# A change to a kernel

A Trainium2 kernel in Tile for eight cores. Each change is traced through the code before it is run; then its result is given, and at the end why.

## The inputs

From the reference program:

~~~python
D_MODEL = 1024
BATCH = 1
SEQ = 2048
DEPTH = 1
DEC_BATCH = 1
DEC_SEQ = 512
PAST_LEN = 128
N_MIXERS = 4
D_FF = 4 * D_MODEL
EPS = 1e-6
POOL_WINDOWS = (2, 4, 8, 16)
N_POOL_GROUPS = len(POOL_WINDOWS)
POOL_GROUP = D_MODEL // N_POOL_GROUPS
CONV_WIDTH = 31
SGU_WIDTH = D_MODEL
SGU_HEADS = 4
SGU_HEAD_DIM = SGU_WIDTH // SGU_HEADS
SGU_CHUNK = 128
FNET_GROUPS = 4
FNET_GROUP = D_MODEL // FNET_GROUPS
N_POOL_LAYERS = (DEPTH - 0 + N_MIXERS - 1) // N_MIXERS
N_CONV_LAYERS = (DEPTH - 1 + N_MIXERS - 1) // N_MIXERS
N_SGU_LAYERS = (DEPTH - 2 + N_MIXERS - 1) // N_MIXERS
N_FNET_LAYERS = (DEPTH - 3 + N_MIXERS - 1) // N_MIXERS
kernel_name = "interleaved_pool_conv_sgu_fourier_encoder"
_drawn_inputs = setup_float32
def setup_float32(seed: int = 0) -> dict:
    key = jax.random.key(0)
    ks = jax.random.split(key, 32)
    D = D_MODEL
    def nrm(k, shape, scale):
        return jax.random.normal(k, shape, jnp.float32) * scale
    def gain(k, shape):
        return 1.0 + 0.05 * jax.random.normal(k, shape, jnp.float32)
    return {
        "x_prompt": nrm(ks[0], (BATCH, SEQ, D), 1.0),
        "x_sample": nrm(ks[1], (DEC_BATCH, DEC_SEQ, D), 1.0),
        "norm_mix_g": gain(ks[2], (DEPTH, D)),
        "norm_mlp_g": gain(ks[3], (DEPTH, D)),
        "w_up": nrm(ks[4], (DEPTH, D, D_FF), D ** -0.5),
        "w_down": nrm(ks[5], (DEPTH, D_FF, D), D_FF ** -0.5),
        "final_norm_g": gain(ks[6], (D,)),
        "pool_w": nrm(ks[7], (N_POOL_LAYERS, N_POOL_GROUPS, POOL_GROUP, POOL_GROUP), POOL_GROUP ** -0.5),
        "pool_scale": gain(ks[8], (N_POOL_LAYERS, D)),
        "conv_w_in": nrm(ks[9], (N_CONV_LAYERS, D, 2 * D), D ** -0.5),
        "conv_b_in": nrm(ks[10], (N_CONV_LAYERS, 2 * D), 0.02),
        "conv_dw": nrm(ks[11], (N_CONV_LAYERS, CONV_WIDTH, D), CONV_WIDTH ** -0.5),
        "conv_dw_b": nrm(ks[12], (N_CONV_LAYERS, D), 0.02),
        "conv_ln_g": gain(ks[13], (N_CONV_LAYERS, D)),
        "conv_ln_b": nrm(ks[14], (N_CONV_LAYERS, D), 0.02),
        "conv_w_out": nrm(ks[15], (N_CONV_LAYERS, D, D), D ** -0.5),
        "conv_b_out": nrm(ks[16], (N_CONV_LAYERS, D), 0.02),
        "sgu_w_in": nrm(ks[17], (N_SGU_LAYERS, D, 2 * SGU_WIDTH), D ** -0.5),
        "sgu_b_in": nrm(ks[18], (N_SGU_LAYERS, 2 * SGU_WIDTH), 0.02),
        "sgu_ln_g": gain(ks[19], (N_SGU_LAYERS, SGU_WIDTH)),
        "sgu_ln_b": nrm(ks[20], (N_SGU_LAYERS, SGU_WIDTH), 0.02),
        "sgu_ws": nrm(ks[21], (N_SGU_LAYERS, SGU_HEADS, SGU_CHUNK, SGU_CHUNK), SGU_CHUNK ** -0.5),
        "sgu_bs": gain(ks[22], (N_SGU_LAYERS, SGU_HEADS, SGU_CHUNK)),
        "sgu_w_out": nrm(ks[23], (N_SGU_LAYERS, SGU_WIDTH, D), SGU_WIDTH ** -0.5),
        "sgu_b_out": nrm(ks[24], (N_SGU_LAYERS, D), 0.02),
        "fnet_w_out": nrm(ks[25], (N_FNET_LAYERS, D, D), D ** -0.5),
        "fnet_b_out": nrm(ks[26], (N_FNET_LAYERS, D), 0.02),
    }
def setup_float32(seed=0):
    import zlib
    import numpy as np
    out = dict(_drawn_inputs(seed))
    spreads = {}
    factors = {}
    for name, (base, spread) in spreads.items():
        noise = np.random.default_rng([zlib.crc32(name.encode()), seed]).standard_normal(out[name].shape)
        drawn = base * np.exp(spread * noise) if base else spread * noise
        out[name] = __import__('jax').numpy.asarray(drawn.astype(out[name].dtype))
    for name, factor in factors.items():
        out[name] = (out[name] * factor).astype(out[name].dtype)
    return out
def setup_inputs():
    return {k: jnp.asarray(v).astype(jnp.bfloat16) for k, v in setup_float32(0).items()}
~~~

## The kernel

This version passes the check below.

~~~python
from contextlib import ExitStack
import ml_dtypes
import numpy as np
import concourse.bass as bass
from concourse import mybir
from concourse.libnrt import PhysicalAddress, get_dma_mask_from_physical, physical_to_logical_core_id
D = 1024
F = 4096
S_P = 2048
S_S = 512
NP_ = 256
NS_ = 64
NT = NP_ + NS_
WINS = (2, 4, 8, 16)
EPS = 1e-6
KT = D // 128
FT = F // 128
DS = D // 2 + 1
ROWS = (128, 128, 112)
REACH = (((0, 136, 0),), ((120, 256, 0),), ((0, 8, 0), (248, 320, 8)))
WID = (136, 136, 80)
PITCH = (144, 144, 80)
BOFF = (0, 4 * PITCH[0], 4 * (PITCH[0] + PITCH[1]))
NBAND = 4 * sum(PITCH)
TOEP = 144
NSTAT = 4 * TOEP
NEND = 4 * WID[2] + NS_
def input_shard_spec():
    return {}
def _rank0_of(arm):
    first = arm.logical - arm.logical % 8
    for k in range(128):
        if physical_to_logical_core_id(k, arm.node_id_4) == first:
            return PhysicalAddress.from_phys(k, node_id=arm.node_id_4)
    raise AssertionError(first)
def _inside(g, t, lo, hi, win):
    a, b = np.maximum(t - win // 2, lo), np.minimum(t + win // 2, hi)
    return (g >= a) & (g < b), b - a
def _table():
    r, t = np.arange(128)[:, None], np.arange(TOEP)[None] - 8
    stat = [_inside(r, t, -999, 999, win)[0] / win - (r == t) for win in WINS]
    ends = np.zeros((8, ROWS[2], NEND), np.float32)
    for pid in range(8):
        own = 256 * pid
        rows_s = min(max(64 * pid - 8, 0), S_S - 80) + np.arange(80)[:, None]
        rows_p = np.concatenate([max(own - 8, 0) + np.arange(16), min(own + 248, S_P - 16) + np.arange(16)])[:, None]
        cols_s = 64 * pid + np.arange(64)[None]
        cols_p = own + np.concatenate([np.arange(8), 248 + np.arange(8)])[None]
        mine = (rows_p >= own) & (rows_p < own + 256)
        for w, win in enumerate(WINS):
            o = w * WID[2]
            full, cnt = _inside(rows_s, cols_s, 0, S_S, win)
            ends[pid, :80, o + 16:o + 80] = full / cnt - (rows_s == cols_s)
            full, cnt = _inside(rows_p, cols_p, 0, S_P, win)
            ends[pid, 80:, o:o + 16] = full / cnt - mine * _inside(rows_p, cols_p, -9999, 9999, win)[0] / win
        ends[pid, :80, 4 * WID[2]:] = rows_s == cols_s
    return np.concatenate(stat, 1).astype(ml_dtypes.bfloat16), ends.astype(ml_dtypes.bfloat16)
def kernel(tc, ins, outs):
    nc = tc.nc
    bf, f32 = mybir.dt.bfloat16, mybir.dt.float32
    AF, OP = mybir.ActivationFunctionType, mybir.AluOpType
    ENG = mybir.EngineType
    ts = bass.ts
    stat_np, ends_np = _table()
    stat_t = nc.inline_tensor(stat_np, name="band_table")
    ends_t = nc.inline_tensor(ends_np, name="ends_table")
    x_p, x_s = ins["x_prompt"][0], ins["x_sample"][0]
    w_up = ins["w_up"][0].rearrange("(k p) f -> p k f", p=128)
    w_dn = ins["w_down"][0].rearrange("(k p) d -> p k d", p=128)
    pool_w = ins["pool_w"][0].rearrange("g (c p) e -> p (g c) e", p=128)
    out_p, out_s = outs[0][0], outs[1][0]
    with ExitStack() as st:
        E = st.enter_context
        c = E(tc.sbuf_pool(name="c", bufs=1))
        wup_pool = E(tc.sbuf_pool(name="wup", bufs=5))
        wk = E(tc.sbuf_pool(name="wk", bufs=3))
        ps = E(tc.psum_pool(name="ps", bufs=8))
        pro = tc.sbuf_pool(name="pro", bufs=1)
        pr = pro.__enter__()
        def bank():
            return ps.tile([128, 512], f32, name="mm")
        pw = pr.tile([128, 8, 256], bf, name="pw")
        gv = pr.tile([24, 128], bf, name="gv")
        scb = pr.tile([128, D], bf, name="scb")
        xt = [pr.tile([128, D], bf, name=f"xt{r}") for r in range(3)]
        stat = c.tile([128, NSTAT], bf, name="stat")
        ends = pr.tile([ROWS[2], NEND], bf, name="ends")
        ident = c.tile([128, 128], bf, name="ident")
        nc.gpsimd.memset(ident[:], 0.0)
        nc.gpsimd.affine_select(out=ident[:], in_=ident[:], compare_op=OP.not_equal, fill=1.0, base=0, pattern=[[-1, 128]], channel_multiplier=1)
        ident = ident[:]
        for i, n in enumerate(("norm_mix_g", "norm_mlp_g")):
            nc.gpsimd.dma_start(out=gv[8 * i:8 * i + 8], in_=ins[n][0].rearrange("(k p) -> k p", p=128))
        nc.gpsimd.dma_start(out=gv[16:24], in_=ins["final_norm_g"].rearrange("(k p) -> k p", p=128))
        for arm in tc.SwitchCoreId([ENG.SP]):
            rank = arm.logical % 8
            own, s0 = 256 * rank, min(max(64 * rank - 8, 0), S_S - 80)
            before, after = max(own - 8, 0), min(own + 248, S_P - 16)
            nc.sync.dma_start(out=xt[0][:], in_=x_p[own:own + 128, :])
            nc.sync.dma_start(out=xt[1][:], in_=x_p[own + 128:own + 256, :])
            nc.sync.dma_start(out=xt[2][0:80], in_=x_s[s0:s0 + 80, :])
            nc.sync.dma_start(out=xt[2][80:96], in_=x_p[before:before + 16, :])
            nc.sync.dma_start(out=xt[2][96:112], in_=x_p[after:after + 16, :])
            nc.sync.dma_start(out=scb[0:32, 0:512], in_=ins["pool_scale"][0:1, 0:512].to_broadcast([32, 512]))
            nc.sync.dma_start(out=stat[:], in_=stat_t[:, :])
            nc.sync.dma_start(out=ends[:], in_=ends_t[rank])
        nc.sync.dma_start(out=pw[:, 0:4], in_=pool_w[:, 0:4])
        nc.sync.dma_start(out=scb[:, 512:D], in_=ins["pool_scale"][0:1, 512:D].to_broadcast([128, 512]))
        nc.sync.dma_start(out=pw[:, 4:8], in_=pool_w[:, 4:8])
        wub = []
        wdn = c.tile([128, FT, D], bf, name="wdn")
        def load_up(b):
            t = wup_pool.tile([128, KT, 512], bf, name="wub")
            for h in range(2 if b < 3 else 1):
                ks = slice(4 * h, 4 * h + 4) if b < 3 else slice(0, KT)
                nc.sync.dma_start(out=t[:, ks], in_=w_up[:, ks, ts(b, 512)])
            wub.append(t)
        for b in range(FT // 4):
            load_up(b)
        for h in range(2):
            for b in range(4):
                nc.sync.dma_start(out=wdn[:, ts(b, 8), ts(h, 512)], in_=w_dn[:, ts(b, 8), ts(h, 512)])
        g3b = c.tile([128, D], bf, name="g3b")
        nc.sync.dma_start(out=g3b[:], in_=ins["final_norm_g"].rearrange("(o d) -> o d", o=1).to_broadcast([128, D]))
        warm = c.tile([128, 512], bf, name="warm")
        nc.vector.memset(warm[:], 1.0)
        ones = warm[:, 0:128]
        epst = c.tile([128, 1], f32, name="epst")
        nc.vector.memset(epst[:], EPS)
        ssq = pr.tile([128, 6], f32, name="ssq")
        nc.vector.memset(ssq[:], 1.0)
        rest = pr.tile([128, 3], f32, name="rest")
        rms = pr.tile([128, 4], f32, name="rms")
        nc.scalar.activation(out=rms[:, 3:4], in_=epst[:], func=AF.Sqrt)
        gcol = c.tile([128, 24], f32, name="gcol")
        pws = pr.tile([128, 8, 256], bf, name="pws")
        diag = c.tile([128, KT, 128], bf, name="diag")
        junk = pr.tile([128, D], bf, name="junk")
        junk2 = [pr.tile([128, 640], bf, name=f"junk2_{r}") for r in range(3)]
        s1 = pr.tile([128, 3], f32, name="s1")
        band = pr.tile([128, NBAND], bf, name="band")
        dT = pr.tile([128, KT, NT], bf, name="dT")
        sq2 = pr.tile([128, KT, NT], bf, name="sq2")
        pad = [c.tile([128, 128], bf, name=f"pad{i}") for i in range(4)]
        x2g = c.tile([128, KT, NT], bf, name="x2g")
        x2r = c.tile([128, KT, NT], bf, name="x2r")
        a2T = c.tile([128, FT, NT], bf, name="a2T")
        xtok = [c.tile([128, KT, 128], bf, name=f"xtok{i}") for i in range(2)]
        s2b = c.tile([128, NT], f32, name="s2b")
        rms2 = c.tile([128, NT], f32, name="rms2")
        def dve_square(r, part, a, b):
            nc.vector.scalar_tensor_tensor(out=junk2[r][0:ROWS[r], 0:b - a], in0=xt[r][0:ROWS[r], a:b], scalar=1.0,
                                           in1=xt[r][0:ROWS[r], a:b], op0=OP.mult, op1=OP.mult,
                                           accum_out=ssq[0:ROWS[r], part:part + 1])
        def act_square(r, part, a, b):
            nc.scalar.activation(out=junk[0:ROWS[r], a:b], in_=xt[r][0:ROWS[r], a:b], func=AF.Square,
                                 accum_out=ssq[0:ROWS[r], part:part + 1])
        def invert(r):
            nc.vector.reciprocal(s1[0:ROWS[r], r:r + 1], rms[0:ROWS[r], r:r + 1])
        def scale_band(r, w0, w1):
            n = ROWS[r]
            to = band[0:n, BOFF[r] + w0 * PITCH[r]:BOFF[r] + w1 * PITCH[r]]
            if r < 2:
                to = to.rearrange("p (w c) -> p w c", w=w1 - w0)[:, :, 0:WID[r]]
                fr = stat[:, w0 * TOEP:w1 * TOEP].rearrange("p (w c) -> p w c", w=w1 - w0)[:, :, 8 - 8 * r:8 - 8 * r + WID[r]]
            else:
                fr = ends[:, w0 * WID[2]:w1 * WID[2]]
            nc.vector.tensor_scalar(out=to, in0=fr, scalar1=s1[0:n, r:r + 1], scalar2=None, op0=OP.mult)
        with tc.manual_schedule(engines={ENG.PE, ENG.DVE, ENG.Activation, ENG.Pool}):
            wp = bank()
            def spin(n):
                for i in range(n):
                    nc.tensor.matmul(wp[:], lhsT=ones, rhs=warm[:], start=True, stop=True)
            for p in range(32, 128, 32):
                nc.gpsimd.tensor_copy(scb[p:p + 32, 0:512], scb[0:32, 0:512])
            def scale_pool(eng, a, n, half=None):
                cols = slice(0, 256) if half is None else ts(half, 128)
                eng.tensor_tensor(
                    out=pws[:, a:a + n, cols].rearrange("p (g c) e -> p g c e", c=2),
                    in0=pw[:, a:a + n, cols].rearrange("p (g c) e -> p g c e", c=2),
                    in1=scb[:, 128 * a:128 * (a + n)].rearrange("p (g c e) -> p g c e", g=n // 2, c=1)[:, :, :, cols].to_broadcast([128, n // 2, 2, 256 if half is None else 128]),
                    op=OP.mult)
            px, pd = {}, {}
            def place(e, homes=None, rs=(0, 1, 2)):
                if e not in px:
                    px[e] = [(0, NT, home[e] if e < 2 else bank(), 0)] if homes is None else [(0, 192, homes[0], 320), (192, NT, homes[1], 320)]
                for r in rs:
                    a, b = ((0, 128), (128, 256), (256, 320))[r]
                    for lo, hi, t, at in px[e]:
                        l, h = max(lo, a), min(hi, b)
                        if l >= h:
                            continue
                        rhs = ident[:, l - a:h - a] if r < 2 else ends[0:80, 4 * WID[2]:]
                        n = ROWS[r] if r < 2 else 80
                        nc.tensor.matmul(t[:, at + l - lo:at + h - lo], lhsT=xt[r][0:n, ts(e, 128)], rhs=rhs,
                                         start=(l == lo and e != 4), stop=False, skip_group_check=True)
            pd[5] = wp
            for k in range(2, 5):
                pd[k] = bank()
            home = [bank(), bank()]
            early = ((0, None), (1, None), (2, (pd[2], pd[3])), (3, (pd[4], pd[5])), (4, home))
            pd[0], pd[1] = bank(), bank()
            spin(6)
            for r in range(2):
                if r:
                    spin(1)
                for e, homes in early:
                    place(e, homes, (r,))
            def root(r):
                n = ROWS[r]
                nc.scalar.activation(out=rms[0:n, r:r + 1], in_=ssq[0:n, 2 * r:2 * r + 1], func=AF.Sqrt, scale=1.0 / D, bias=rest[0:n, r:r + 1])
            def share(r):
                n = ROWS[r]
                nc.vector.tensor_scalar(out=rest[0:n, r:r + 1], in0=ssq[0:n, 2 * r + 1:2 * r + 2], scalar1=1.0 / D, scalar2=EPS, op0=OP.mult, op1=OP.add)
            act_square(0, 0, 0, 512)
            dve_square(0, 1, 512, D)
            share(0)
            act_square(1, 2, 0, 448)
            dve_square(1, 3, 448, D)
            root(0)
            act_square(2, 4, 0, 608)
            dve_square(2, 5, 608, D)
            share(1)
            share(2)
            gps = pd[0][:, NT:NT + 24]
            nc.tensor.matmul(gps, lhsT=gv[:], rhs=ident[0:24, 0:24], start=True, stop=True, skip_group_check=True)
            for e, homes in early:
                place(e, homes, (2,))
            root(1)
            root(2)
            nc.scalar.activation(out=gcol[:], in_=gps, func=AF.Copy)
            invert(0)
            scale_band(0, 0, 4)
            invert(1)
            invert(2)
            scale_band(1, 0, 1)
            scale_band(2, 0, 4)
            scale_band(1, 1, 4)
            scale_pool(nc.vector, 0, 2, 0)
            scale_pool(nc.gpsimd, 0, 2, 1)
            for h in range(2):
                scale_pool(nc.gpsimd, 2, 2, h)
            for g in range(2, 4):
                scale_pool(nc.gpsimd, 2 * g, 2)
            def pooled(k, r):
                for i, (a, b, o) in enumerate(REACH[r]):
                    o += BOFF[r] + (k // 2) * PITCH[r]
                    nc.tensor.matmul(pd[k][:, a:b], lhsT=xt[r][0:ROWS[r], ts(k, 128)], rhs=band[0:ROWS[r], o:o + b - a],
                                     start=(r == 0 and k not in (2, 3, 4, 5)), stop=(r == 2 and i == 1), skip_group_check=True)
            def drain_pooled(k):
                if k % 2:
                    nc.scalar.activation(out=dT[:, k], in_=pd[k][:, 0:NT], func=AF.Copy, scale=gcol[:, k:k + 1])
                else:
                    nc.vector.tensor_scalar(out=dT[:, k], in0=pd[k][:, 0:NT], scalar1=gcol[:, k:k + 1], scalar2=None, op0=OP.mult)
            def fold(b, a):
                nc.vector.tensor_tensor(out=sq2[:, a], in0=sq2[:, a], in1=sq2[:, b], op=OP.add)
            def mix(e):
                g = e // 2
                for cc in range(2):
                    for lo, hi, t, at in px[e]:
                        nc.tensor.matmul(t[:, at:at + hi - lo], lhsT=pws[:, 2 * g + cc, ts(e % 2, 128)], rhs=dT[:, 2 * g + cc, lo:hi],
                                         start=False, stop=(cc == 1), skip_group_check=True)
            def settle(e):
                for lo, hi, t, at in px[e]:
                    nc.scalar.activation(out=x2r[:, e, lo:hi], in_=t[:, at:at + hi - lo], func=AF.Copy)
                nc.vector.tensor_scalar(out=x2g[:, e], in0=x2r[:, e], scalar1=gcol[:, 8 + e:9 + e], scalar2=None, op0=OP.mult)
                if e % 2 or e == 6:
                    nc.vector.tensor_tensor(out=sq2[:, e], in0=x2r[:, e], in1=x2r[:, e], op=OP.mult)
                else:
                    nc.gpsimd.tensor_tensor(out=sq2[:, e], in0=x2r[:, e], in1=x2r[:, e], op=OP.mult)
            for k in range(6):
                pooled(k, 0)
            for ks in ((0, 1), (2, 3, 4, 5)):
                for r in (1, 2):
                    for k in ks:
                        pooled(k, r)
                        if r == 2:
                            drain_pooled(k)
            zz = []
            def up_k(ft, k):
                b = wub[ft // 4]
                nc.tensor.matmul(zz[ft][:, 0:NT], lhsT=b[:, k, ts(ft % 4, 128)], rhs=x2g[:, k], start=(k == 0), stop=(k == KT - 1))
            def more_pooled(k):
                pd[k] = bank()
                for r in range(3):
                    pooled(k, r)
                drain_pooled(k)
            mix(0)
            mix(1)
            more_pooled(6)
            settle(0)
            settle(1)
            mix(2)
            settle(2)
            more_pooled(7)
            mix(3)
            settle(3)
            zz.append(bank())
            zz.append(bank())
            for k in range(KT):
                for ft in range(2):
                    up_k(ft, k)
                for e in {1: (4,), 2: (5,), 3: (6, 7)}.get(k, ()):
                    if e > 4:
                        place(e)
                    mix(e)
                    settle(e)
            for j in range(4, KT):
                nc.gpsimd.tensor_scalar(out=diag[:, j], in0=ident, scalar1=gcol[:, 16 + j:17 + j], scalar2=None, op0=OP.mult)
            for t in pad:
                nc.gpsimd.memset(t[:], 0.0)
            def up_evac(ft):
                t = wk.tile([128, NT], bf, name="relu")
                nc.vector.scalar_tensor_tensor(out=t[:], in0=zz[ft][:, 0:NT], scalar=0.0, in1=s2b[:], op0=OP.max, op1=OP.mult)
                nc.scalar.activation(out=a2T[:, ft], in_=t[:], func=AF.Square)
            def up(ft):
                zz.append(bank())
                for k in range(KT):
                    up_k(ft, k)
            fold(7, 6)
            fold(5, 4)
            fold(6, 4)
            fold(3, 2)
            fold(1, 0)
            fold(2, 0)
            fold(4, 0)
            up(2)
            up(3)
            q = bank()
            nc.tensor.matmul(q[:, 0:NT], lhsT=ones, rhs=sq2[:, 0], start=True, stop=True)
            nc.scalar.activation(out=rms2[:], in_=q[:, 0:NT], func=AF.Sqrt, scale=1.0 / D, bias=epst[:])
            nc.vector.reciprocal(s2b[:], rms2[:])
            for ft in range(4):
                up_evac(ft)
            blocks = [(ci, bd, bt) for ci in range(2) for bd in range(4) for bt in range(4)]
            for ft in range(4, FT):
                up(ft)
                up_evac(ft)
                for ci, bd, bt in blocks[32 * (ft - 4) // (FT - 4):32 * (ft - 3) // (FT - 4)]:
                    t0 = 128 * ci + 32 * bt
                    nc.vector.transpose(out=xtok[ci][32 * bt:32 * bt + 32, :, 32 * bd:32 * bd + 32],
                                        in_=x2r[32 * bd:32 * bd + 32, :, t0:t0 + 32])
            pro.__exit__(None, None, None)
            rvp = E(tc.sbuf_pool(name="rvp", bufs=1, reuse_waits="tile"))
            near = [rvp.tile([128, 3, D], bf, name=f"near{i}") for i in range(2)]
            far = [rvp.tile([128, 4, D], bf, name=f"far{i}") for i in range(2)]
            near.append(rvp.tile([128, 2, DS], f32, name="near2"))
            far.append(rvp.tile([128, 2, DS], f32, name="far2"))
            os_near = rvp.tile([128, 2, D], bf, name="os_near")
            os_far = rvp.tile([128, 2, D], bf, name="os_far")
            ysend = rvp.tile([64, DS], f32, name="ysend")
            ysend_y = ysend[:].bitcast(bf)
            nc.gpsimd.memset(near[2][:], 0.0)
            nc.gpsimd.memset(far[2][:], 0.0)
            shared = [t[:] for t in near + far]
            cc = E(tc.collective(replica_groups=[list(range(8))], shared_outs=shared, sems=7))
            GROUPS = (((1, 2, 3, 4, 5, 6, 7),), ((1, 2), (3, 4, 5), (6, 7)), ((1, 2), (3, 4, 5), (6, 7)))
            FIRST = (0, 1, 4)
            def slot(ci, r):
                if ci < 2:
                    return near[ci][:, r - 1] if r < 4 else far[ci][:, r - 4]
                if r < 4:
                    return near[2][64:128, 0] if r == 3 else near[2][64 * (r - 1):64 * r, 1]
                return far[2][64 * (r % 2):64 * (r % 2) + 64, (r - 4) // 2]
            def send(ci, src, a, b, first=False, last=False):
                for arm in tc.SwitchCoreId([ENG.Pool]):
                    rank = arm.logical % 8
                    if rank == 0:
                        if first:
                            cc.wait_entry_barrier(synchronizes=shared)
                        if last:
                            for g, ranks in enumerate(GROUPS[ci]):
                                cc.wait_inc(cc.sems[FIRST[ci] + g], (3 if ci == 2 else 1) * sum(16 if r < 4 else 8 for r in ranks),
                                            acquire=[near[0][:], far[0][:]] if ci == 0 else [slot(ci, r) for r in ranks])
                        continue
                    to = _rank0_of(arm)
                    dst = slot(ci, rank)[:, a:b]
                    sem = cc.sems[FIRST[ci] + [g for g, ranks in enumerate(GROUPS[ci]) if rank in ranks][0]]
                    cc.remote_dma(dst, src[:, a:b], remote_sem=sem, pid=to.pnc, routing_id=to.rid,
                                  dma_engine_mask=get_dma_mask_from_physical(arm.pa.phys, to.phys))
            def store(*pairs):
                for arm in tc.SwitchCoreId([ENG.SP]):
                    if arm.logical % 8 == 0:
                        for to, fr in pairs:
                            nc.sync.dma_start(out=to, in_=fr)
            def gather(ci, yo):
                send(ci, yo, 0, D, first=(ci == 0), last=True)
                dst = out_p.rearrange("(r c p) d -> c p r d", c=2, p=128)[ci]
                if ci == 0:
                    store((dst[:, 0], yo[:]), (dst[:, 1:4], near[0][:]), (dst[:, 4:8], far[0][:]))
                else:
                    store((dst[:, 0], yo[:]), (dst[:, 1:3], near[1][:, 0:2]), (dst[:, 3], near[1][:, 2]),
                          (dst[:, 4:6], far[1][:, 0:2]), (dst[:, 6:8], far[1][:, 2:4]))
            def down(j, c0, n, mid):
                m = bank()
                fuse = c0 == 256 and j == KT - 1
                if fuse:
                    nc.tensor.matmul(m[:, 0:n], lhsT=ident, rhs=x2r[:, j, c0:c0 + n], start=True, stop=False)
                for f in range(FT):
                    nc.tensor.matmul(m[:, 0:n], lhsT=wdn[:, f, ts(j, 128)], rhs=a2T[:, f, c0:c0 + n],
                                     start=(f == 0 and not fuse), stop=(f == FT - 1))
                    if f == 20 and mid:
                        mid()
                u = wk.tile([128, 128], bf, name="u") if n == 128 else pad[j % 2]
                sq = pad[2] if fuse else wk.tile([128, 128], bf, name="sq")
                if fuse:
                    nc.scalar.activation(out=sq[:, 0:n], in_=m[:, 0:n], func=AF.Square)
                    nc.scalar.activation(out=u[:, 0:n], in_=m[:, 0:n], func=AF.Copy)
                else:
                    nc.vector.tensor_tensor(out=u[:, 0:n], in0=m[:, 0:n], in1=x2r[:, j, c0:c0 + n], op=OP.add)
                    nc.scalar.activation(out=sq[:, 0:n], in_=u[:, 0:n], func=AF.Square)
                return u, sq
            def add_up(j, sq, acc):
                if j == 0:
                    nc.gpsimd.tensor_copy(acc[0][:, 0:64], sq[:, 0:64])
                elif j < KT - 1:
                    nc.gpsimd.tensor_tensor(out=acc[j == KT - 2][:, 0:64], in0=acc[0][:, 0:64], in1=sq[:, 0:64], op=OP.add)
            def to_rows(j, ug, bds):
                to = ysend_y[:, 0:D].rearrange("p (k d) -> p k d", d=128)
                for bd in bds:
                    for bt in range(2):
                        nc.vector.transpose(out=to[32 * bt:32 * bt + 32, j - 1:j + 1, 32 * bd:32 * bd + 32],
                                            in_=ug[32 * bd:32 * bd + 32, :, 32 * bt:32 * bt + 32])
            def post(j, u, sq, y, ss, acc):
                if j == KT - 1:
                    nc.tensor.matmul(ss[:, 0:1], lhsT=acc[1][:], rhs=ones[:, 0:1], start=True, stop=False)
                    nc.tensor.matmul(ss[:, 0:1], lhsT=sq[:], rhs=ones[:, 0:1], start=False, stop=True)
                nc.tensor.matmul(y[:, ts(j - 4, 128)], lhsT=u[:], rhs=diag[:, j], start=True, stop=True)
            def root3(n, ss):
                r3 = wk.tile([128, 1], f32, name="r3")
                nc.scalar.activation(out=r3[0:n], in_=ss[0:n, 0:1], func=AF.Sqrt, scale=1.0 / D, bias=epst[0:n])
                return r3
            z = c.tile([128, D], bf, name="z")
            zg = c.tile([128, D], bf, name="zg")
            def down_rows(ci):
                yo = c.tile([128, D], bf, name=f"yo{ci}")
                ss = wk.tile([128, 4], f32, name="ss")
                xr = xtok[ci][:].rearrange("p k d -> p (k d)")
                for h in range(2):
                    m = bank()
                    hs = ts(h, 512)
                    for f in range(FT):
                        nc.tensor.matmul(m[:], lhsT=a2T[:, f, ts(ci, 128)], rhs=wdn[:, f, hs], start=(f == 0), stop=(f == FT - 1))
                    nc.vector.tensor_tensor(out=z[:, hs], in0=m[:], in1=xr[:, hs], op=OP.add)
                    nc.scalar.activation(out=yo[:, hs], in_=z[:, hs], func=AF.Square, accum_out=ss[:, h:h + 1])
                    eng = nc.vector if h else nc.gpsimd
                    eng.tensor_tensor(out=zg[:, hs], in0=z[:, hs], in1=g3b[:, hs], op=OP.mult)
                    if h == 0:
                        nc.vector.tensor_scalar(out=ss[:, 2:3], in0=ss[:, 0:1], scalar1=1.0 / D, scalar2=EPS, op0=OP.mult, op1=OP.add)
                r3 = wk.tile([128, 1], f32, name="r3")
                nc.scalar.activation(out=r3[:], in_=ss[:, 1:2], func=AF.Sqrt, scale=1.0 / D, bias=ss[:, 2:3])
                def rest():
                    s3 = wk.tile([128, 1], f32, name="s3")
                    nc.vector.reciprocal(s3[:], r3[:])
                    nc.scalar.activation(out=yo[:, 0:512], in_=zg[:, 0:512], func=AF.Copy, scale=s3[:])
                    nc.vector.tensor_scalar(out=yo[:, 512:1024], in0=zg[:, 512:1024], scalar1=s3[:], scalar2=None, op0=OP.mult)
                    gather(ci, yo)
                return rest
            def scale_rows(eng, to, fr, h=None):
                s3 = fr[:, D // 2:DS]
                fr = fr.bitcast(bf)[:, 0:D] if h is None else fr.bitcast(bf)[:, ts(h, 512)]
                if eng is nc.scalar:
                    eng.activation(out=to, in_=fr, func=AF.Copy, scale=s3)
                else:
                    eng.tensor_scalar(out=to, in0=fr, scalar1=s3, scalar2=None, op0=OP.mult)
            def sample_post(j, y, ss):
                if j == 5:
                    nc.scalar.activation(out=ysend_y[:, 512:768], in_=y[0:64, 0:256], func=AF.Copy)
                elif j == 6:
                    nc.scalar.activation(out=ysend_y[:, 768:896], in_=y[0:64, 256:384], func=AF.Copy)
                    send(2, ysend, 256, 448)
                elif j == 7:
                    r3 = root3(64, ss)
                    nc.vector.tensor_copy(ysend_y[:, 896:D], y[0:64, 384:512])
                    nc.vector.reciprocal(ysend[:, D // 2:DS], r3[0:64])
                    send(2, ysend, 448, DS, last=True)
                    dst = out_s.rearrange("(s q) d -> q s d", q=128)
                    scale_rows(nc.vector, os_near[0:64, 0], ysend[:])
                    for h in range(2):
                        scale_rows(nc.vector, os_near[:, 1, ts(h, 512)], near[2][:, 1], h)
                    scale_rows(nc.scalar, os_near[64:128, 0], near[2][64:128, 0])
                    for h in range(2):
                        scale_rows(nc.vector, os_far[:, h], far[2][:, h])
                    store((out_s[0:64], os_near[0:64, 0]), (out_s[64:192, 0:512], os_near[:, 1, 0:512]),
                          (out_s[64:192, 512:D], os_near[:, 1, 512:D]), (dst[:, 2], os_far[:, 0]),
                          (out_s[192:256], os_near[64:128, 0]), (dst[:, 3], os_far[:, 1]))
            down_rows(0)()
            later = [down_rows(1)]
            pend = None
            y = bank()
            ss = bank()
            acc = (wk.tile([128, 128], f32, name="acc"), pad[3])
            ug = ready = None
            for j in range(KT):
                u, sq = down(j, 256, 64, pend)
                pend = None
                while later:
                    later.pop()()
                add_up(j, sq, acc)
                if ready:
                    to_rows(*ready)
                    ready = None
                    if j == 4:
                        send(2, ysend, 0, 256)
                if j < 4:
                    if j % 2 == 0:
                        ug = wk.tile([128, 2, 64], bf, name="ug")
                    nc.scalar.activation(out=ug[:, j % 2], in_=u[:, 0:64], func=AF.Copy, scale=gcol[:, 16 + j:17 + j])
                    if j % 2:
                        ready = (j, ug, range(4))
                    continue
                def pend(a=(j, u, sq, y, ss, acc)):
                    post(*a)
                    sample_post(a[0], y, ss)
            pend()
~~~

## The check

Each version is built for the chip and then run in the instruction-level simulator with its race detector on. The run must end, and the outputs must be finite and agree with the reference within bounds. A version can fail by a data race, a semaphore race, a deadlock, NaN or inf, wrong values, a read of memory that it has not written, or a refusal by the build. The simulator fills memory that was never written with NaN and refuses most reads of bytes that still belong to an earlier tile. Tile gives a tile its slot at its first write; tiles of one tag take their slots in the order in which the code first writes them, while other ready work may be reordered; a deadlock over slots is found when the kernel is built.

## Change 1, to the kernel above

~~~diff
--- before.py
+++ after.py
@@ -468,7 +468,7 @@
                     nc.scalar.activation(out=ysend_y[:, 512:768], in_=y[0:64, 0:256], func=AF.Copy)
                 elif j == 6:
                     nc.scalar.activation(out=ysend_y[:, 768:896], in_=y[0:64, 256:384], func=AF.Copy)
-                    send(2, ysend, 256, 448)
+                    send(2, ysend, 0, 448)
                 elif j == 7:
                     r3 = root3(64, ss)
                     nc.vector.tensor_copy(ysend_y[:, 896:D], y[0:64, 384:512])
@@ -500,8 +500,6 @@
                 if ready:
                     to_rows(*ready)
                     ready = None
-                    if j == 4:
-                        send(2, ysend, 0, 256)
                 if j < 4:
                     if j % 2 == 0:
                         ug = wk.tile([128, 2, 64], bf, name="ug")
~~~

### Trace

1. The diff, in order.
   - Hunk 1, `sample_post`, branch `j == 6`: `send(2, ysend, 256, 448)` becomes `send(2, ysend, 0, 448)`. It touches `ysend` [64, 513] f32, the slots of `near[2]` and `far[2]`, and `cc.sems[4..6]`.
   - Hunk 2, main loop: `if j == 4: send(2, ysend, 0, 256)` goes. It touches the same buffers and semaphores, and removes one remote DMA per sending rank.

2. Who writes `ysend` columns 0:448 f32, which are bf16 columns 0:896 of `ysend_y`, before the send at j == 6? `to_rows` is called with `ready = (1, ug, range(4))` in trip j = 2 and fills blocks 0 and 1, bf16 0:256. In trip j = 4 it is called with (3, ...) and fills 256:512. `sample_post(5)` copies 512:768, and `sample_post(6)` copies 768:896 one line before the send. Every transpose covers bt 0 and 1 (64 rows) and bd 0..3 (128 columns). The whole range is therefore written first, and Tile orders the read behind those writes. No unwritten read here.

3. Is the wider DMA legal in shape? `slot(2, rank)` is a 64-partition slice of `near[2]` or `far[2]`, each [128, 2, 513]. The slice `[:, 0:448]` against `src[:, 0:448]` is 64 x 448 on both sides. The two sends 0:448 and 448:513 tile the row without overlap or gap. The data side of the change is complete.

4. Does the missing send at j == 4 take a needed entry barrier with it? `first` is true only for `ci == 0`, in `gather(0, yo)`, so the removed call held no `cc.wait_entry_barrier`. On rank 0 the removed call went through `if rank == 0`, found `first` and `last` false, and reached `continue`. Nothing was waited for there.

5. How many increments arrive on `cc.sems[4..6]`? Each call of `send` on a rank other than 0 issues one `cc.remote_dma(..., remote_sem=sem, ...)`. For `ci == 2` the calls are now j == 6 and j == 7: two DMAs per rank, where there were three (j == 4, 6, 7).

6. What does rank 0 ask for? The `last=True` call at j == 7 runs `cc.wait_inc(cc.sems[FIRST[ci] + g], (3 if ci == 2 else 1) * sum(16 if r < 4 else 8 for r in ranks), ...)`. That line is outside the diff, and the 3 stands.
   - Group 0, ranks (1, 2), sem 4: asked 3 * 32 = 96; arriving 2 * 32 = 64.
   - Group 1, ranks (3, 4, 5), sem 5: asked 3 * (16 + 8 + 8) = 96; arriving 2 * 32 = 64.
   - Group 2, ranks (6, 7), sem 6: asked 3 * 16 = 48; arriving 2 * 16 = 32.

7. Could a larger DMA post more increments? The increment per DMA is 16 or 8 by sending rank in the waiting formula. `ci == 0` and `ci == 1` use factor 1 with a single send of [128, 1024] bf16, while `ci == 2` used factor 3 with three sends as small as 64 x 65 f32. The count follows the number of DMAs, not their bytes. The Trainium skill, on its DMA page, likewise has the semaphore count the participating engines' completions, with the total per DMA fixed by its increment. Size does not supply the third share.

8. Could another send top up sems 4..6? `FIRST = (0, 1, 4)`: ci 0 has one group and uses sem 0; ci 1 has three and uses sems 1, 2, 3; ci 2 uses 4, 5, 6. The sets are disjoint, `sems=7`, and no other `remote_dma` exists. The shortfall stays.

9. What does rank 0 do then? Its Pool queue stops at the first `wait_inc`, on sem 4 at 64 of 96. The scaling of `near[2]` into `os_near` and of `far[2]` into `os_far` needs the slots acquired there, and the stores follow. The wait can never be met on any schedule, so the core does not finish.

10. Ranking. The earlier stages, ci 0 and ci 1, keep their counts of one DMA per rank. The reads of `ysend` are ordered, and the shapes fit. The only fault is the stale factor 3 against two DMAs, and it is certain. Forecast: rank 0 waits for ever at the last sample gather, a hang found in the run or by whatever check sees the unmet count.

Verdict before the run: it deadlocks (chance of passing: 2 in 100).

### Result

The version deadlocked.

~~~text
concourse.bass_interp.DeadlockException: Deadlock detected!
 Core 0 deadlocked waiting for Sem96 (barrier_Pool_Activation_PE_DVE_SP_gather), sem=1 is_ge 4 in instruction I-24782
 Core 0 deadlocked waiting for Sem106 (collective_5_88), sem=64 is_ge 96 in instruction I-33900
~~~

## Trying a fix

Steps 5 and 6 found this fault. Sem106 (collective_5_88) at 64 against 96 fits their sem 4 or sem 5: both receive 2 * 32 and announce 3 * 32. The announced factor 3 must become 2. Only step 9's Pool-queue stop is off: the wait holds dependents and the kernel's end.

~~~diff
--- before.py
+++ after.py
@@ -371,5 +371,5 @@
                         if last:
                             for g, ranks in enumerate(GROUPS[ci]):
-                                cc.wait_inc(cc.sems[FIRST[ci] + g], (3 if ci == 2 else 1) * sum(16 if r < 4 else 8 for r in ranks),
+                                cc.wait_inc(cc.sems[FIRST[ci] + g], (2 if ci == 2 else 1) * sum(16 if r < 4 else 8 for r in ranks),
                                             acquire=[near[0][:], far[0][:]] if ci == 0 else [slot(ci, r) for r in ranks])
                         continue
~~~

With factor 2 the three sample groups announce 64, 64 and 32, exactly what the sends at j == 6 and j == 7 deliver, so every increment is counted and none can race. The two column ranges 0:448 and 448:513 cover each row, and all writers of ysend precede their send. The entry barrier stays in the first gather. The remaining risk is a hidden ordering fault from the later, wider send, which looks small. Chance of passing: 95 in 100.

The patched version passed the check.

The patched version passed, so the announced totals now match what the two sends per rank deliver, and the ordering fault that the forecast allowed for did not appear. It was not run on a chip. The patch cures the fault: it changes only the factor for `ci == 2`, keeps the merged send whole and gives up no part of the change.

## Why change 1 failed

The rule is that the total announced in `cc.wait_inc` must not exceed the increments delivered, here by the remote DMAs, and these go by the number of DMAs and the increment of each (here 16 or 8 by sending rank), not by their bytes. A smaller total leaves increments uncounted, and such an increment races unless it is ordered after the wait or after the increments that the wait counted. The call executes nothing here; the later reads of the acquired slots and the end of the kernel wait for the count.

Before the change, three sends per rank matched the 3.

A chip would be harmed too, since the missing increments come from DMAs that no code issues (not run).

The trace in hindsight. The forecast of a deadlock was right. Steps 5 and 6 decided it.

Step 9 is false in "Its Pool queue stops at the first `wait_inc`, on sem 4 at 64 of 96". That call only declares the count and holds no engine. The printed wait fits sem 4 and sem 5 alike, so nothing printed ties it to sem 4.

Step 7 holds: in the group printed the larger DMA added no increments, and the patched version, which announces two shares per rank in all three groups, passed. Step 2's "Every transpose covers bt 0 and 1" holds for each call of `to_rows`, not for each single `nc.vector.transpose`, which takes one `bd` and one `bt`; the coverage it concludes stands.

To carry over. When a change adds, splits, merges or removes remote sends, recount the increments per rank on each semaphore and compare them with the total announced in `cc.wait_inc`, since the factor may stand in a line the change does not touch.
